# A change to a kernel

A Trainium2 kernel in Tile. Each change is traced through the code before it is run; then its result is given, and at the end why.

## The inputs

From the reference program:

~~~python
D_MODEL = 1024
BATCH = 1
SEQ = 1024
DEPTH = 2
N_MEM = 256
X_HEADS = 4
X_HEAD_DIM = 128
X_WIDTH = X_HEADS * X_HEAD_DIM
MLA_HEADS = 12
QK_NOPE = 128
QK_ROPE = 64
V_HEAD = 128
Q_LORA = 384
KV_LORA = 256
ROPE_THETA = 10000.0
MIX_WIDTH = MLA_HEADS * V_HEAD
INNER = MIX_WIDTH + X_WIDTH
RWKV_HEAD = 64
RWKV_HEADS = MIX_WIDTH // RWKV_HEAD
DECAY_LORA = 64
ICLR_LORA = 64
GN_EPS = 64e-5
NORM_EPS = 1e-6
Q_BLOCK = 128
N_MIXERS = 2
N_MLA = (DEPTH + 1) // 2
N_RWKV = DEPTH // 2
MLA_IN = Q_LORA + KV_LORA + QK_ROPE + X_WIDTH + INNER
RWKV_SHIFT = 3 * MIX_WIDTH + DECAY_LORA + ICLR_LORA
RWKV_IN = RWKV_SHIFT + X_WIDTH + INNER
kernel_name = 'hybrid_mla_rwkv7_memxattn_gated'
_first_inputs = setup_inputs
_narrow_inputs = setup_inputs
~~~

The reference program's inputs, by name, type and shape:

~~~text
x: float32 [1, 1024, 1024]
mem: float32 [1, 256, 1024]
positions: int32 [1, 1024]
norm_g: float32 [2, 1024]
mem_norm_g: float32 [2, 1024]
w_mem_kv: float32 [2, 1024, 1024]
w_in_mla: float32 [1, 1024, 3264]
mla_q_norm_g: float32 [1, 384]
mla_kv_norm_g: float32 [1, 256]
mla_w_uq: float32 [1, 384, 2304]
mla_w_ukv: float32 [1, 256, 3072]
w_in_rwkv: float32 [1, 1024, 7296]
rwkv_mu: float32 [1, 4736]
rwkv_w0: float32 [1, 1536]
rwkv_w2: float32 [1, 64, 1536]
rwkv_a0: float32 [1, 1536]
rwkv_a2: float32 [1, 64, 1536]
rwkv_k_k: float32 [1, 1536]
rwkv_k_a: float32 [1, 1536]
rwkv_r_k: float32 [1, 1536]
rwkv_gn_w: float32 [1, 1536]
rwkv_gn_b: float32 [1, 1536]
w_out: float32 [2, 2048, 1024]
final_g: float32 [1024]
~~~

## The kernel

This version passes the check below.

~~~python
from contextlib import ExitStack
import numpy as np
import concourse.bass as bass
from concourse import mybir
F32 = mybir.dt.float32
F32R = mybir.dt.float32r
BF16 = mybir.dt.bfloat16
I32 = mybir.dt.int32
AF = mybir.ActivationFunctionType
ALU = mybir.AluOpType
AX = mybir.AxisListType
PSUM = bass.MemoryType.PSUM
DRAM = bass.MemoryType.DRAM
P = 128
T = 512
S = 1024
D = 1024
NH = 12
C0 = float(np.exp(-0.5))
ATT_SCALE = float(192.0 ** -0.5)
MEM_SCALE = float(128.0 ** -0.5)
NEG = -1.0e30
TWO_PI = 6.283185307179586
HALF_PI = 1.5707963267948966
RC1 = 6.28125
RC2 = float(np.float32(round((TWO_PI - RC1) * 2.0**21) / 2.0**21))
RC3 = float(np.float32(TWO_PI - RC1 - RC2))
CI, CONES, CB, CB64, CAM, CU, CMASK, CCOL = 0, 128, 256, 384, 512, 768, 1024, 1152
NCST = CCOL + 8
PNG, PMG, PFG, PQG, PKVG, PMU, PW0 = 0, 16, 32, 40, 43, 45, 82
PA0, PKK, PKA, PRK, PGW, PGB = PW0 + 12, PW0 + 24, PW0 + 36, PW0 + 48, PW0 + 60, PW0 + 72
NPRM = PW0 + 84
def interleave(*gens):
    live = [[0, n, g] for g, n in gens]
    while live:
        it = min(live, key=lambda x: (x[0] + 1) / x[1])
        it[0] += 1
        if next(it[2], "end") == "end":
            live.remove(it)
class Build:
    def __init__(self, tc, A, st):
        self.tc, self.nc, self.A = tc, tc.nc, A
        self.n = 0
        pool = lambda name, bufs, **kw: st.enter_context(tc.tile_pool(name=name, bufs=bufs, **kw))
        self.const = pool("const", 1)
        self.wp = pool("w", 2)
        self.ws = pool("ws", 4)
        self.smp = pool("sm", 4)
        self.heap = pool("heap", 65)
        self.mmp = pool("mmp", 2, space=PSUM)
        self.dram = pool("dram", 1, space=DRAM)
        self.ysp = [None, None]
        dt = lambda s: self.dram.tile([P, T], F32, tag=s, name=s)
        self.mkd = [[dt(f"mk{l}{i}") for i in range(2)] for l in range(2)]
        self.mvd = [[dt(f"mv{l}{i}") for i in range(2)] for l in range(2)]
        self.carry = [self.dram.tile([P, P], F32, tag=f"cr{p}", name=f"cr{p}") for p in range(NH)]
        self.setup()
    def name(self, s):
        self.n += 1
        return f"{s}_{self.n}"
    def g(self, shape=(P, T), dt=F32, s="g"):
        return self.heap.tile(list(shape), dt, tag="g", name=self.name(s))
    def c(self, shape, dt, s):
        return self.const.tile(list(shape), dt, tag=s, name=s)
    def setup(self):
        nc, A = self.nc, self.A
        self.cst = self.c([P, NCST], F32, "cst")
        nc.sync.dma_start(self.cst[:], A["cst"])
        self.prm = self.c([P, NPRM], F32, "prm")
        nc.sync.dma_start(self.prm[:], A["prm"])
        self.ident = self.cst[:, CI : CI + P]
        self.ones = self.cst[:, CONES : CONES + P]
        self.bones = self.cst[:, CB : CB + P]
        self.b64 = self.cst[:, CB64 : CB64 + P]
        self.col = lambda i: self.cst[:, CCOL + i : CCOL + i + 1]
        self.eps_n = self.col(1)
        self.eps_g = self.col(2)
        self.omu = self.c([P, 37], F32, "omu")
        nc.vector.tensor_scalar(self.omu[:], self.prm[:, PMU : PMU + 37], -1.0, 1.0, ALU.mult, ALU.add)
        self.oka = self.c([P, 12], F32, "oka")
        nc.vector.tensor_scalar(self.oka[:], self.prm[:, PKA : PKA + 12], -1.0, 1.0, ALU.mult, ALU.add)
    def pc(self, i):
        return self.prm[:, i : i + 1]
    def split(self, hi, lo, src):
        self.nc.scalar.copy(hi, src)
        self.nc.vector.tensor_sub(lo, src, hi.bitcast(F32))
    def split_scaled(self, src, scale, s):
        hi, lo = self.g(dt=F32R, s=s + "h"), self.g(dt=F32R, s=s + "l")
        self.nc.scalar.activation(hi[:], src, AF.Copy, scale=scale)
        self.nc.vector.scalar_tensor_tensor(lo[:], src, scale, hi[:].bitcast(F32), ALU.mult, ALU.subtract)
        return hi, lo
    def split_g(self, src, s):
        hi, lo = self.g(dt=F32R, s=s + "h"), self.g(dt=F32R, s=s + "l")
        self.split(hi[:], lo[:], src)
        return hi, lo
    def weights(self, src, cols=1024):
        nc = self.nc
        raw = self.wp.tile([P, 1024], F32, tag="wr", name=self.name("wr"))
        nc.sync.dma_start(raw[:, :cols], src)
        res = []
        for c in range(0, cols, T):
            n = min(T, cols - c)
            hi = self.ws.tile([P, T], F32R, tag="wh", name=self.name("wh"))
            lo = self.ws.tile([P, T], F32R, tag="wl", name=self.name("wl"))
            nc.scalar.copy(hi[:, :n], raw[:, c : c + n])
            nc.gpsimd.tensor_sub(lo[:, :n], raw[:, c : c + n], hi[:, :n].bitcast(F32))
            res.append((hi, lo))
        return res
    def mm3(self, ps, a, b, start, stop):
        mm = self.nc.tensor.matmul
        mm(ps, a[0], b[0], start=start, stop=False)
        mm(ps, a[0], b[1], start=False, stop=False)
        mm(ps, a[1], b[0], start=False, stop=stop)
    def mmt(self):
        return self.mmp.tile([P, T], F32, tag="mm", name=self.name("mm"))
    def gemm(self, ps, w, x, K, cw=128):
        per = T // cw
        for k in range(K):
            hi, lo = w[k // per]
            o = (k % per) * cw
            self.mm3(ps, (hi[:, o : o + cw], lo[:, o : o + cw]), x[k], k == 0, k == K - 1)
    def squares(self, acc, x, N=T):
        nc = self.nc
        if acc is None:
            acc = self.g(s="sqa")
            nc.scalar.activation(acc[:, :N], x, AF.Square)
        else:
            sq = self.g(s="sqb")
            nc.scalar.activation(sq[:, :N], x, AF.Square)
            nc.vector.tensor_add(acc[:, :N], acc[:, :N], sq[:, :N])
        return acc
    def rstd(self, acc, width, aux, N=T):
        nc = self.nc
        ps = aux()
        nc.tensor.matmul(ps[:, :N], self.ones, acc[:, :N], start=True, stop=True)
        std = self.g(s="std")
        nc.scalar.activation(std[:, :N], ps[:, :N], AF.Sqrt, bias=self.eps_n, scale=1.0 / width)
        r = self.g(s="rstd")
        nc.vector.reciprocal(r[:, :N], std[:, :N])
        return r
    def normed(self, x, gcol, r, N=T):
        t = self.g(s="nrm")
        self.nc.vector.scalar_tensor_tensor(t[:, :N], x, self.pc(gcol), r[:, :N], ALU.mult, ALU.mult)
        return t
    def mem_kv(self, l, aux):
        nc, A = self.nc, self.A
        raw = []
        for i in range(4):
            t = self.g(s="memr")
            nc.sync.dma_start(t[:], A["memT"][:, i * T : (i + 1) * T])
            raw.append(t)
        half = lambda k: raw[k // 2][:, (k % 2) * 256 : (k % 2) * 256 + 256]
        acc = None
        for k in range(8):
            acc = self.squares(acc, half(k), 256)
        r = self.rstd(acc, D, aux, 256)
        ms = []
        for i in range(4):
            t = self.g(s="mn")
            for j in range(2):
                k = 2 * i + j
                nc.vector.scalar_tensor_tensor(
                    t[:, j * 256 : j * 256 + 256], half(k), self.pc(PMG + l * 8 + k), r[:, :256], ALU.mult, ALU.mult
                )
            hi, lo = self.split_g(t[:], "m")
            for j in range(2):
                ms.append((hi[:, j * 256 : j * 256 + 256], lo[:, j * 256 : j * 256 + 256]))
        mk, mv = [], []
        for h in range(4):
            if h % 2 == 0:
                mk.append(self.g([P, 2, 256], s="mk"))
            w = self.weights(A["wmk"][l, h])
            ps = self.mmt()
            self.gemm(ps[:, :256], w, ms, 8)
            nc.scalar.copy(mk[-1][:, h % 2, :], ps[:, :256])
        for cb in range(2):
            ws = self.weights(A["wmv"][l, cb, 0]) + self.weights(A["wmv"][l, cb, 1])
            ps = self.mmt()
            for mb in range(2):
                for k in range(8):
                    hi, lo = ws[k // 2]
                    o = (k % 2) * 256
                    m = tuple(x[:, mb * P : mb * P + P] for x in ms[k])
                    self.mm3(
                        ps[:, mb * 256 : mb * 256 + 256], m, (hi[:, o : o + 256], lo[:, o : o + 256]), k == 0, k == 7
                    )
            t = self.g(s="mv")
            nc.scalar.copy(t[:], ps[:])
            mv.append(t)
        for i, t in enumerate(mk):
            nc.sync.dma_start(self.mkd[l][i][:].rearrange("p (h m) -> p h m", h=2), t[:])
        for i, t in enumerate(mv):
            nc.sync.dma_start(self.mvd[l][i][:], t[:])
    def softmax(self, segs, out=None):
        nc = self.nc
        sm = self.smp.tile([P, 8], F32, tag="sm", name=self.name("sm"))
        n = len(segs)
        for i, (ps, own, _) in enumerate(segs):
            nc.vector.tensor_reduce(sm[:, i : i + 1], ps[:, :own], AX.X, ALU.max, negate=True)
        if n > 1:
            nc.vector.tensor_tensor(out=sm[:, 0:1], in0=sm[:, 0:1], in1=sm[:, 1:2], op=ALU.min)
        out = out or [self.g(s="p") for _ in segs]
        for i, (p, (ps, own, full)) in enumerate(zip(out, segs)):
            nc.scalar.activation(p[:, :own], ps[:, :own], AF.Exp, bias=sm[:, 0:1], accum_out=sm[:, 2 + i : 3 + i])
            if own < full:
                nc.gpsimd.memset(p[:, own:full], 0.0)
        if n > 1:
            nc.vector.tensor_tensor(out=sm[:, 2:3], in0=sm[:, 2:3], in1=sm[:, 3:4], op=ALU.add)
        nc.vector.reciprocal(sm[:, 4:5], sm[:, 2:3])
        for p, (ps, own, _) in zip(out, segs):
            nc.vector.tensor_scalar_mul(p[:, :own], p[:, :own], sm[:, 4:5])
        return out
    def mem_attn(self, l, h, q, s_tile, pt_tile, o_tile):
        nc = self.nc
        raw = self.g(s="mkr")
        nc.sync.dma_start(raw[:, :256], self.mkd[l][h // 2][:, h % 2 * 256 : h % 2 * 256 + 256])
        src = self.mvd[l][h // 2][:].rearrange("p (b c) -> p b c", b=2)[:, :, h % 2 * P : h % 2 * P + P]
        nc.sync.dma_start(raw[:, 256:].rearrange("p (b c) -> p b c", b=2), src)
        k = self.g(dt=F32R, s="mks")
        self.split(k[:, :256], k[:, 256:], raw[:, :256])
        k = (k[:, :256], k[:, 256:])
        v = self.g([P, 2, 2, P], F32R, s="mvs")
        self.split(v[:, 0], v[:, 1], raw[:, 256:].rearrange("p (b c) -> p b c", b=2))
        pr = []
        for j in range(4):
            ps = s_tile()
            self.mm3(ps[:, :256], (q[0][:, j * P : j * P + P], q[1][:, j * P : j * P + P]), k, True, True)
            if j % 2 == 0:
                p = self.g(s="mp")
            pr.append(p[:, j % 2 * 256 : j % 2 * 256 + 256])
            self.softmax([(ps, 256, 256)], [pr[j]])
        ps_o = o_tile()
        for mb in range(2):
            pt = pt_tile()
            for j in range(4):
                nc.tensor.transpose(pt[:, j * P : j * P + P], pr[j][:, mb * P : mb * P + P], self.ident)
            hl = self.split_g(pt[:], "mpt")
            self.mm3(ps_o[:], (v[:, 0, mb, :], v[:, 1, mb, :]), (hl[0][:], hl[1][:]), mb == 0, mb == 1)
        return ps_o
    def out_proj(self, l, hf, xin, keep):
        nc, A = self.nc, self.A
        ys = []
        for k in range(16):
            t = self.g(s="yr")
            nc.sync.dma_start(t[:], self.ysp[l][k][hf][:])
            ys.append(self.split_g(t[:], "y"))
        acc = None
        for m in range(8):
            xr = self.g(s="xr")
            nc.sync.dma_start(xr[:], xin(m, hf))
            ws = self.weights(A["wo"][l, m, 0]) + self.weights(A["wo"][l, m, 1])
            ps = self.mmt()
            self.gemm(ps[:], ws, [(a[:], b[:]) for a, b in ys], 16)
            nc.vector.tensor_add(xr[:], ps[:], xr[:])
            keep(m, xr)
            acc = self.squares(acc, xr[:])
        return acc
    def norm_split(self, load, acc, gcol, aux):
        r = self.rstd(acc, D, aux)
        out = []
        for k in range(8):
            hi, lo = self.split_g(self.normed(load(k)[:], gcol + k, r)[:], "xn")
            out.append((hi[:], lo[:]))
        return out
    def layer0(self):
        nc, A, tc = self.nc, self.A, self.tc
        with ExitStack() as st:
            pool = lambda name, bufs, **kw: st.enter_context(tc.tile_pool(name=name, bufs=bufs, **kw))
            lp = pool("l0", 1)
            psb = pool("l0b", 6, space=PSUM)
            b_tile = lambda: psb.tile([P, T], F32, tag="b", name=self.name("b"))
            tl = lambda shape, dt, s: lp.tile(list(shape), dt, tag=s, name=s)
            self.mem_kv(0, b_tile)
            xn = []
            for hf in range(2):
                xs = []
                for k in range(8):
                    t = self.g(s="x")
                    nc.sync.dma_start(t[:], A["xT"][k * P : k * P + P, hf * T : hf * T + T])
                    xs.append(t)
                acc = None
                for t in xs:
                    acc = self.squares(acc, t[:])
                xn.append(self.norm_split(lambda k: xs[k], acc, PNG, b_tile))
            cos, sin = tl([P, S], F32, "cos"), tl([P, S], F32, "sin")
            for hf in range(2):
                pi = self.heap.tile([P, T], I32, tag="g", name=self.name("pos"))
                nc.sync.dma_start(pi[:], A["pos"][:, hf * T : hf * T + T].broadcast_to([P, T]))
                ang, n = self.g(s="ang"), self.g(s="rn")
                nc.vector.tensor_copy(ang[:], pi[:])
                nc.vector.tensor_scalar_mul(ang[:], ang[:], self.col(0))
                nc.vector.tensor_scalar_mul(n[:], ang[:], 1.0 / TWO_PI)
                ni = self.heap.tile([P, T], I32, tag="g", name=self.name("ni"))
                nc.vector.tensor_copy(ni[:], n[:])
                nc.vector.tensor_copy(n[:], ni[:])
                for rc in (RC1, RC2, RC3):
                    nc.vector.scalar_tensor_tensor(ang[:], n[:], -rc, ang[:], ALU.mult, ALU.add)
                for sg in (1.0, -1.0):
                    nc.vector.tensor_scalar(n[:], ang[:], sg, TWO_PI / 2, ALU.mult, ALU.is_gt)
                    nc.vector.scalar_tensor_tensor(ang[:], n[:], -sg * TWO_PI, ang[:], ALU.mult, ALU.add)
                nc.vector.tensor_scalar(ang[:], ang[:], 3.1415925, -3.1415925, ALU.min, ALU.max)
                sl = slice(hf * T, hf * T + T)
                nc.scalar.activation(sin[:, sl], ang[:], AF.Sin)
                nc.vector.tensor_scalar_mul(sin[:, sl], sin[:, sl], self.col(4))
                nc.vector.scalar_tensor_tensor(n[:], ang[:], -1.0, ang[:], ALU.mult, ALU.max)
                nc.scalar.activation(cos[:, sl], n[:], AF.Sin, bias=self.col(3), scale=-1.0)
            def proj(i, evict):
                w = self.weights(A["wu0"][i])
                for hf in range(2):
                    ps = self.mmt()
                    self.gemm(ps[:], w, xn[hf], 8)
                    evict(hf, ps)
            def lora(i0, n, gcol, tag, alloc):
                raw = [[None] * n for _ in range(2)]
                for i in range(n):
                    def ev(hf, ps, i=i):
                        t = self.g(s="c")
                        nc.scalar.copy(t[:], ps[:])
                        raw[hf][i] = t
                    proj(i0 + i, ev)
                res = []
                for hf in range(2):
                    acc = None
                    for t in raw[hf]:
                        acc = self.squares(acc, t[:])
                    r = self.rstd(acc, n * P, b_tile)
                    res.append([])
                    for i in range(n):
                        t = self.normed(raw[hf][i][:], gcol + i, r)
                        hi, lo = (alloc(f"{tag}{x}{hf}{i}") for x in "hl")
                        self.split(hi[:], lo[:], t[:])
                        res[hf].append((hi, lo))
                return res
            def rope(ps, hf, scale=1.0):
                sl = slice(hf * T, hf * T + T)
                q, sw, t = self.g(s="rq"), self.g(s="rs"), self.g(s="rt")
                nc.scalar.activation(q[:], ps[:], AF.Copy, scale=scale)
                for b in range(4):
                    nc.sync.dma_start(sw[32 * b : 32 * b + 32, :], q[32 * (b ^ 1) : 32 * (b ^ 1) + 32, :])
                nc.vector.tensor_mul(t[:], q[:], cos[:, sl])
                nc.gpsimd.tensor_mul(sw[:], sw[:], sin[:, sl])
                nc.vector.tensor_add(t[:], t[:], sw[:])
                return t
            idb, msk = tl([P, P], BF16, "idb"), tl([P, P], BF16, "msk")
            nc.vector.tensor_copy(idb[:], self.ident)
            nc.vector.tensor_copy(msk[:], self.cst[:, CMASK : CMASK + P])
            self.ysp[0] = [[self.dram.tile([P, T], F32, tag=f"y0_{k}_{hf}", name=f"y0_{k}_{hf}") for hf in range(2)] for k in range(16)]
            gsp = [[self.dram.tile([P, T], F32, tag=f"g0_{k}_{hf}", name=f"g0_{k}_{hf}") for hf in range(2)] for k in range(16)]
            gates = {}
            def gate(m):
                def ev(hf, ps):
                    t = self.g(s="sg")
                    nc.scalar.activation(t[:], ps[:], AF.Silu)
                    if m < 12:
                        nc.sync.dma_start(gsp[m][hf][:], t[:])
                    else:
                        gates[m, hf] = t
                proj(10 + m, ev)
            for h in range(4):
                gate(12 + h)
                qs = [None, None]
                def ev_q(hf, ps):
                    qs[hf] = self.split_scaled(ps[:], MEM_SCALE, "qm")
                proj(6 + h, ev_q)
                for hf in range(2):
                    q = (qs[hf][0][:], qs[hf][1][:])
                    po = self.mem_attn(0, h, q, b_tile, b_tile, b_tile)
                    y = self.g(s="y")
                    nc.vector.tensor_mul(y[:], po[:], gates[12 + h, hf][:])
                    nc.sync.dma_start(self.ysp[0][12 + h][hf][:], y[:])
            cq = lora(0, 3, PQG, "cq", lambda s: tl([P, T], F32R, s))
            ckv = lora(3, 2, PKVG, "ckv", lambda s: self.g(dt=F32R, s=s))
            kr = []
            def ev_kr(hf, ps):
                kr.append(self.split_g(rope(ps, hf)[:], "kr"))
            proj(5, ev_kr)
            for m in range(12):
                gate(m)
            c_at = lambda c, hf: [(t[0][:], t[1][:]) for t in c[hf]]
            heads = [dict() for _ in range(NH)]
            def project(h):
                hp, hd = h // 2, heads[h]
                if h % 2 == 0:
                    w = self.weights(A["wuq"][12 + hp], 384)
                    hd["qr"], heads[h + 1]["qr"] = [], []
                    for hf in range(2):
                        ps = self.mmt()
                        self.gemm(ps[:], w, c_at(cq, hf), 3)
                        t = rope(ps, hf, ATT_SCALE)
                        a, b = self.g(dt=F32R, s="qsa"), self.g(dt=F32R, s="qsb")
                        nc.scalar.copy(a[0:64, :], t[0:64, :])
                        nc.scalar.copy(b[64:128, :], t[64:128, :])
                        nc.vector.tensor_sub(a[64:128, :], t[0:64, :], a[0:64, :].bitcast(F32))
                        nc.vector.tensor_sub(b[0:64, :], t[64:128, :], b[64:128, :].bitcast(F32))
                        hd["qr"].append(a)
                        heads[h + 1]["qr"].append(b)
                        yield
                hd["qn"], hd["kn"] = [], []
                w = self.weights(A["wuq"][h], 384)
                for hf in range(2):
                    ps = self.mmt()
                    self.gemm(ps[:], w, c_at(cq, hf), 3)
                    hd["qn"].append(self.split_scaled(ps[:], ATT_SCALE, "qn"))
                    yield
                w = self.weights(A["wkn"][h], 256)
                for hf in range(2):
                    ps = self.mmt()
                    self.gemm(ps[:], w, c_at(ckv, hf), 2)
                    hd["kn"].append(self.split_g(ps[:], "kn"))
                    yield
                if h % 2 == 0:
                    w = self.weights(A["wv"][hp], 512)[0]
                    hd["v"] = heads[h + 1]["v"] = []
                    for tb in range(4):
                        ps = self.mmt()
                        for j in range(2):
                            t0 = (tb % 2 * 2 + j) * P
                            for k in range(2):
                                c = ckv[tb // 2][k]
                                self.mm3(
                                    ps[:, j * 256 : j * 256 + 256],
                                    (c[0][:, t0 : t0 + P], c[1][:, t0 : t0 + P]),
                                    (w[0][:, k * 256 : k * 256 + 256], w[1][:, k * 256 : k * 256 + 256]),
                                    k == 0,
                                    k == 1,
                                )
                        hd["v"].append(self.split_g(ps[:], "v"))
                        yield
            def scores(h, gq):
                hd = heads[h]
                hf, nk = gq // 2, (gq + 1) * 256
                mm = nc.tensor.matmul
                res = []
                for j in range(2):
                    q0 = gq % 2 * 256 + j * P
                    own = nk - (1 - j) * P
                    qh, ql = (x[:, q0 : q0 + P] for x in hd["qn"][hf])
                    qs = hd["qr"][hf][:, q0 : q0 + P]
                    segs = []
                    for kh in range((nk + T - 1) // T):
                        k0, n = kh * T, min(T, nk - kh * T)
                        kn = hd["kn"][kh]
                        ps = b_tile()
                        o = ps[:, :n]
                        mm(o, qh, kn[0][:, :n], start=True, stop=False)
                        mm(o, qh, kn[1][:, :n], start=False, stop=False)
                        mm(o, ql, kn[0][:, :n], start=False, stop=False)
                        mm(o, qs, kr[kh][0][:, :n], start=False, stop=False)
                        last = k0 + n == nk
                        mm(o, qs, kr[kh][1][:, :n], start=False, stop=not last)
                        if last:
                            mm(ps[:, own - k0 - P : own - k0], idb[:], msk[:], start=False, stop=True)
                        segs.append((ps, min(n, own - k0), n))
                    res.append(self.softmax(segs))
                return res
            def values(h, gq, pr):
                hd = heads[h]
                nk = (gq + 1) * 256
                if gq % 2 == 0:
                    hd["gt"], hd["y"] = self.g(s="gt"), self.g(s="y")
                    nc.sync.dma_start(hd["gt"][:], gsp[h][gq // 2][:])
                po = b_tile()
                for kb2 in range(nk // 256):
                    pt = b_tile()
                    for i in range(2):
                        for j in range(2):
                            o, kb = i * 256 + j * P, kb2 * 2 + i
                            src = pr[j][kb // 4][:, kb % 4 * P : kb % 4 * P + P]
                            nc.tensor.transpose(pt[:, o : o + P], src, self.ident)
                    hl = self.split_g(pt[:], "pt")
                    for i in range(2):
                        kb = kb2 * 2 + i
                        v = hd["v"][kb // 2]
                        o = (kb % 2) * 256 + h % 2 * P
                        self.mm3(
                            po[:, :256],
                            (v[0][:, o : o + P], v[1][:, o : o + P]),
                            (hl[0][:, i * 256 : i * 256 + 256], hl[1][:, i * 256 : i * 256 + 256]),
                            kb == 0,
                            kb == nk // P - 1,
                        )
                sl = slice(gq % 2 * 256, gq % 2 * 256 + 256)
                nc.vector.tensor_mul(hd["y"][:, sl], po[:, :256], hd["gt"][:, sl])
                if gq % 2 == 1:
                    nc.sync.dma_start(self.ysp[0][h][gq // 2][:], hd["y"][:])
            def attend():
                tasks = [(h, gq) for h in range(NH) for gq in range(4)]
                pr = scores(*tasks[0])
                for i, t in enumerate(tasks):
                    nxt = scores(*tasks[i + 1]) if i + 1 < len(tasks) else None
                    yield
                    values(*t, pr)
                    pr = nxt
                    yield
            for _ in project(0):
                pass
            for _ in project(1):
                pass
            att = attend()
            for h in range(NH):
                nxt = project(h + 2) if h + 2 < NH else iter(())
                for i in range(8):
                    next(att)
                    next(nxt, None)
                for _ in nxt:
                    pass
    def layer1(self, x1, accs):
        nc, A, tc = self.nc, self.A, self.tc
        with ExitStack() as st:
            pool = lambda name, bufs, **kw: st.enter_context(tc.tile_pool(name=name, bufs=bufs, **kw))
            lp = pool("l1", 1)
            ip = pool("l1i", 1)
            psa = pool("l1a", 2, space=PSUM)
            psb = pool("l1b", 1, space=PSUM)
            psc = pool("l1c", 2, space=PSUM)
            psy = pool("l1y", 1, space=PSUM)
            a_tile = lambda: psa.tile([P, T], F32, tag="a", name=self.name("a"))
            b_tile = lambda: psb.tile([P, T], F32, tag="b", name=self.name("b"))
            c_tile = lambda: psc.tile([P, T], F32, tag="c", name=self.name("c"))
            y_tile = lambda: psy.tile([P, T], F32, tag="y", name=self.name("y"))
            tl = lambda shape, dt, s: lp.tile(list(shape), dt, tag=s, name=s)
            rmask = tl([P, T], F32, "rmask")
            nc.gpsimd.memset(rmask[:], 1.0)
            nc.gpsimd.memset(rmask[:].rearrange("p (c t) -> p c t", t=64)[:, :, 0:1], 0.0)
            prev = tl([P, 37], F32, "prev")
            nc.vector.memset(prev[:], 0.0)
            ARs = [tl([P, 8, 256], F32, f"AR{i}") for i in range(3)]
            XTs = [tl([P, 8, 64], F32, f"XT{i}") for i in range(2)]
            U2 = tl([P, 4, P], F32, "U2")
            for t in ARs + XTs + [U2]:
                nc.gpsimd.memset(t[:], 0.0)
            self.ysp[1] = [[self.dram.tile([P, T], F32, tag=f"y1_{k}_{hf}", name=f"y1_{k}_{hf}") for hf in range(2)] for k in range(16)]
            am = self.cst[:, CAM : CAM + 256]
            env = dict(rmask=rmask, am=am, ip=ip, a_tile=a_tile, b_tile=b_tile, c_tile=c_tile, y_tile=y_tile)
            xns, twa = [None, None], tl([P, T], F32, "twa")
            items = [dict(AR=ARs[i % 3], XT=XTs[i % 2], U2=U2, p=i % NH, hf=i // NH, twa=twa) for i in range(2 * NH)]
            def proj(i, hf):
                w = self.weights(A["wu1"][i])
                ps = self.mmt()
                self.gemm(ps[:], w, xns[hf], 8)
                return ps
            def shifted(i, hf):
                ps = proj(i, hf)
                t = self.g(s="u")
                nc.scalar.activation(t[:], ps[:], AF.Copy, scale=self.omu[:, i : i + 1])
                mu = self.pc(PMU + i)
                nc.vector.scalar_tensor_tensor(t[:, 1:], ps[:, : T - 1], mu, t[:, 1:], ALU.mult, ALU.add)
                pv = prev[:, i : i + 1]
                nc.vector.scalar_tensor_tensor(t[:, 0:1], pv, mu, t[:, 0:1], ALU.mult, ALU.add)
                if hf == 0:
                    nc.vector.tensor_copy(pv, ps[:, T - 1 :])
                return t
            def begin(hf):
                def load(k):
                    t = self.g(s="x1")
                    nc.sync.dma_start(t[:], x1(k, hf))
                    return t
                xns[hf] = self.norm_split(load, accs[hf], PNG + 8, a_tile)
            def low_rank(hf):
                wa = shifted(36, hf)
                nc.scalar.activation(twa[0:64, :], wa[0:64, :], AF.Tanh)
                nc.vector.tensor_copy(twa[64:128, :], wa[64:128, :])
            def gate(m, hf):
                ps = proj(41 + m, hf)
                sg = self.g(s="sg")
                nc.scalar.activation(sg[:], ps[:], AF.Silu)
                return sg
            def gated(m, hf, mix, sg):
                nc.vector.tensor_mul(sg[:], mix, sg[:])
                nc.sync.dma_start(self.ysp[1][m][hf][:], sg[:])
            def project(i):
                d = items[i]
                for j, n in enumerate("rkv"):
                    d[n] = shifted(12 * j + d["p"], d["hf"])
                    yield
            def early_gates(*its):
                for i in its:
                    items[i]["sg"] = gate(items[i]["p"], items[i]["hf"])
                    yield
            def scan(i):
                d = items[i]
                if "sg" not in d:
                    d["sg"] = gate(d["p"], d["hf"])
                    yield
                yield from self.scan(d, env)
                gated(d["p"], d["hf"], d["y"][:], d["sg"])
                yield
            def mem_head(h, hf):
                ps = proj(37 + h, hf)
                q = self.split_scaled(ps[:], MEM_SCALE, "qm")
                yield
                sg = gate(12 + h, hf)
                yield
                po = self.mem_attn(1, h, (q[0][:], q[1][:]), a_tile, a_tile, y_tile)
                gated(12 + h, hf, po[:], sg)
            def memory():
                self.mem_kv(1, a_tile)
                yield
            N = 2 * NH
            stages = [(project, 4), (lambda i: self.prep(items[i], env), 18), (lambda i: self.invert(items[i], env), 13), (scan, 13)]
            extra = {1: [(memory(), 1)]}
            for h in range(4):
                extra.setdefault(8 + h, []).append((mem_head(h, 0), 4))
                extra.setdefault(N - 1 + h, []).append((mem_head(h, 1), 4))
            extra[11].append((early_gates(9, 10, 11), 4))
            begin(0)
            low_rank(0)
            for step in range(N + 3):
                if step == NH:
                    begin(1)
                gens = []
                for i, (f, n) in reversed(list(enumerate(stages))):
                    if 0 <= step - i < N:
                        gens.append((f(step - i), n))
                interleave(*gens, *extra.get(step, []))
                if step == NH:
                    low_rank(1)
    def prep(self, d, env):
        p, r, k, v, AR = (d[x] for x in ("p", "r", "k", "v", "AR"))
        twa = d["twa"]
        rmask, am, a_tile = (env[x] for x in ("rmask", "am", "a_tile"))
        nc = self.nc
        mm = nc.tensor.matmul
        V, G, ACT = nc.vector, nc.gpsimd, nc.scalar
        ck = lambda t: t[:].rearrange("p (c t) -> p c t", t=64)
        w2 = self.wp.tile([P, P], F32, tag="w2", name=self.name("w2"))
        nc.sync.dma_start(w2[:], self.A["w2a2"][:, p * P : p * P + P])
        sig, a = self.g(s="sig"), self.g(s="a")
        ps = a_tile()
        mm(ps[:], w2[0:64, :], twa[0:64, :], start=True, stop=True)
        ACT.activation(sig[:], ps[:], AF.Sigmoid, bias=self.pc(PW0 + p))
        ps = a_tile()
        mm(ps[:], w2[64:128, :], twa[64:128, :], start=True, stop=True)
        ACT.activation(a[:], ps[:], AF.Sigmoid, bias=self.pc(PA0 + p))
        yield
        sq = self.g(s="sq")
        ACT.activation(sq[:], k[:], AF.Square, scale=self.pc(PKK + p))
        ps = a_tile()
        mm(ps[:], self.bones, sq[:], start=True, stop=True)
        V.tensor_scalar_max(sq[:], ps[:], 1e-24)
        ACT.activation(sq[:], sq[:], AF.Sqrt)
        V.reciprocal(sq[:], sq[:])
        yield
        kk = sq
        V.scalar_tensor_tensor(kk[:], k[:], self.pc(PKK + p), sq[:], ALU.mult, ALU.mult)
        rk = self.g(s="rk")
        V.tensor_scalar(rk[:], a[:], self.pc(PKA + p), self.oka[:, p : p + 1], ALU.mult, ALU.add)
        G.tensor_mul(k[:], rk[:], k[:])
        G.tensor_mul(a[:], a[:], kk[:])
        yield
        V.scalar_tensor_tensor(rk[:], r[:], self.pc(PRK + p), k[:], ALU.mult, ALU.mult)
        ps = a_tile()
        mm(ps[:], self.bones, rk[:], start=True, stop=True)
        bonus = rk
        V.tensor_mul(bonus[:], ps[:], v[:])
        yield
        L, Dm, Dx = self.g(s="L"), self.g(s="Dm"), sig
        V.tensor_tensor_scan(L[:], rmask[:], sig[:], 0.0, ALU.mult, ALU.add)
        mid = ck(L)[:, :, 31:32]
        V.tensor_tensor(out=ck(Dm), in0=ck(L), in1=mid.broadcast_to([P, 8, 64]), op=ALU.subtract)
        G.tensor_sub(Dx[:], Dm[:], sig[:])
        f = self.smp.tile([P, 16], F32, tag="f", name=self.name("f"))
        dend = ck(Dm)[:, :, 63:64].rearrange("p c o -> p (c o)")
        lmid = mid.rearrange("p c o -> p (c o)")
        V.tensor_tensor(out=f[:, 0:7], in0=dend[:, 0:7], in1=lmid[:, 1:8], op=ALU.add)
        V.tensor_copy(f[:, 7:8], dend[:, 7:8])
        V.tensor_copy(f[:, 8:9], lmid[:, 0:1])
        ACT.activation(f[:, 0:9], f[:, 0:9], AF.Exp, scale=-C0)
        ACT.activation(L[:], Dm[:], AF.Exp, scale=-C0)
        ACT.activation(Dx[:], Dx[:], AF.Exp, scale=-C0)
        ACT.activation(Dm[:], Dm[:], AF.Exp, scale=C0)
        yield
        BK = [self.g([P, 4, P], s="BK") for _ in range(2)]
        SAV, BKT, AM = [], [], []
        for hd in range(2):
            rows, c0 = slice(hd * 64, hd * 64 + 64), hd * 64
            V.scalar_tensor_tensor(AR[rows, :, c0 : c0 + 64], ck(kk)[rows], -1.0, ck(Dx)[rows], ALU.mult, ALU.mult)
            V.tensor_mul(AR[rows, :, 128 + c0 : 128 + c0 + 64], ck(r)[rows], ck(L)[rows])
        for i in range(2):
            cs = slice(i * 4, i * 4 + 4)
            V.tensor_mul(BK[i][:, :, 0:64], ck(a)[:, cs], ck(Dm)[:, cs])
            V.tensor_mul(BK[i][:, :, 64:128], ck(k)[:, cs], ck(Dm)[:, cs])
        yield
        ps = a_tile()
        for i in range(4):
            nc.tensor.transpose(ps[:, i * P : i * P + P], v[:, i * P : i * P + P], self.ident)
        pv = ps[:].rearrange("p (c f) -> p c f", f=P)
        for i in range(2):
            SAV.append(self.g([P, 4, P], s="SAV"))
            sv = SAV[i][64:128].rearrange("p (c two) f -> p c two f", two=2)
            ACT.copy(sv[:, :, 0, :], pv[0:64, 2 * i : 2 * i + 2, :])
            ACT.copy(sv[:, :, 1, :], pv[64:128, 2 * i : 2 * i + 2, :])
        for i in range(2):
            yield
            ps = a_tile()
            for j in range(4):
                nc.tensor.transpose(ps[:, j * P : j * P + P], BK[i][:, j, :], self.ident)
            BKT.append(self.g([P, 4, P], s="BKT"))
            ACT.copy(BKT[i][:].rearrange("p c f -> p (c f)"), ps[:])
        yield
        for i in range(4):
            yield
            ps = a_tile()
            for j in range(2):
                c = 2 * i + j
                mm(ps[:, j * 256 : j * 256 + 256], BK[c // 4][:, c % 4, :], AR[:, c, :], start=True, stop=True)
            AM.append(self.g([P, 2, 256], s="AM"))
            V.tensor_tensor(
                out=AM[i][:], in0=ps[:].rearrange("p (c f) -> p c f", f=256),
                in1=am.unsqueeze(1).broadcast_to([P, 2, 256]), op=ALU.mult,
            )
        yield
        sysd = self.dram.tile([2, 16, 32, 32], F32, tag=f"sys{p % 2}", name=self.name("sysd"))
        inv = self.g([P, 16, 32], s="inv")
        A21 = inv[0:32]
        for b in range(2):
            for i in range(4):
                src = AM[i][32 * b : 32 * b + 32, :, 0:128].rearrange("p c (h t) -> p c h t", h=2)
                dst = sysd[b, 4 * i : 4 * i + 4].rearrange("(c h) r t -> r c h t", h=2)
                for c in range(2):
                    nc.sync.dma_start(dst[:, c], src[:, c, :, 32 * b : 32 * b + 32])
        for i in range(4):
            src = AM[i][0:32, :, 0:128].rearrange("p c (h t) -> p c h t", h=2)
            ACT.copy(A21[:, 4 * i : 4 * i + 4, :].rearrange("p (c h) t -> p c h t", h=2), src[:, :, :, 32:64])
        d.update(f=f, SAV=SAV, BKT=BKT, AM=AM, bonus=bonus, inv=inv, sysd=sysd)
    def invert(self, d, env):
        XT, U2, inv, sysd = (d[x] for x in ("XT", "U2", "inv", "sysd"))
        A21 = inv[0:32]
        ip, b_tile = env["ip"], env["b_tile"]
        nc = self.nc
        mm = nc.tensor.matmul
        V, G, ACT = nc.vector, nc.gpsimd, nc.scalar
        As = ip.tile([P, 32, 32], F32, tag="As", name=self.name("As"))
        nc.sync.dma_start(
            As[:].rearrange("p a b -> p (a b)"),
            sysd[:].rearrange("b s r t -> (b s) (r t)").unsqueeze(1).broadcast_to([32, 4, 1024]),
        )
        U = ip.tile([P, 32, 8], F32, tag="U", name=self.name("U"))
        tmp = ip.tile([P, 32, 8], F32, tag="tmp", name=self.name("tmp"))
        E = V
        E.tensor_copy(U[:].rearrange("p a b -> p (a b)"), self.cst[:, CU : CU + 256])
        for u in range(31, 0, -1):
            if u % 4 == 0:
                yield
            i0 = u // 4
            n = 8 - i0
            E.tensor_tensor(
                out=tmp[:, 0:u, 0:n], in0=As[:, 0:u, u : u + 1].broadcast_to([P, u, n]),
                in1=U[:, u : u + 1, i0:8].broadcast_to([P, u, n]), op=ALU.mult,
            )
            E.tensor_tensor(out=U[:, 0:u, i0:8], in0=U[:, 0:u, i0:8], in1=tmp[:, 0:u, 0:n], op=ALU.add)
        yield
        Uc = [inv[32:64], inv[64:96]]
        for ih in range(2):
            yield
            ps = b_tile()
            for i in range(4):
                nc.tensor.transpose(ps[0:32, i * P : i * P + P], U[:, :, ih * 4 + i], self.ident)
            for b in range(2):
                src = ps[0:32, :].rearrange("p (i s c) -> p i s c", i=4, c=4)[:, :, b * 16 : b * 16 + 16, :]
                dst = Uc[b][:, :, ih * 16 : ih * 16 + 16].rearrange("p s (i c) -> p i s c", c=4)
                ACT.copy(dst, src)
        yield
        X1 = self.g([32, 16, 32], s="X1")
        V.transpose(X1[:].rearrange("p a b -> p (a b)"), Uc[0].rearrange("p a b -> p (a b)"))
        for q in range(4):
            V.tensor_copy(
                U2[32 * q : 32 * q + 32, :, 32 * q : 32 * q + 32],
                Uc[1].rearrange("p (g q) t -> p g q t", q=4)[:, :, q, :],
            )
        for hd in range(2):
            r0 = hd * 64
            for b in range(2):
                V.tensor_copy(
                    XT[r0 + 32 * b : r0 + 32 * b + 32, :, 32 * b : 32 * b + 32],
                    Uc[b].rearrange("p (c h) t -> p c h t", h=2)[:, :, hd, :],
                )
        ps = b_tile()
        for g4 in range(4):
            mm(
                ps[:, g4 * P : g4 * P + P],
                A21[:, 4 * g4 : 4 * g4 + 4, :].rearrange("p s t -> p (s t)"),
                X1[:, 4 * g4 : 4 * g4 + 4, :].rearrange("p s t -> p (s t)"),
                start=True, stop=True,
            )
        yield
        M1 = self.g([P, 4, 32], s="M1")
        for q in range(4):
            ACT.copy(
                M1[32 * q : 32 * q + 32], ps[32 * q : 32 * q + 32, :].rearrange("p (g f) -> p g f", f=P)[:, :, 32 * q : 32 * q + 32]
            )
        ps = b_tile()
        for g4 in range(4):
            mm(ps[0:32, g4 * P : g4 * P + P], M1[:, g4, :], U2[:, g4, :], start=True, stop=True)
        for hd in range(2):
            src = ps[0:32, :].rearrange("p (c h t) -> p c h t", h=2, t=32)
            ACT.copy(XT[hd * 64 : hd * 64 + 32, :, 32:64], src[:, :, hd, :])
    def scan(self, d, env):
        p, hf, AR, XT, f, SAV, BKT, AM, bonus = (d[x] for x in ("p", "hf", "AR", "XT", "f", "SAV", "BKT", "AM", "bonus"))
        c_tile, y_tile = env["c_tile"], env["y_tile"]
        nc = self.nc
        mm = nc.tensor.matmul
        V, G, ACT = nc.vector, nc.gpsimd, nc.scalar
        ck = lambda t: t[:].rearrange("p (c t) -> p c t", t=64)
        S0 = self.g([P, 4, P], s="S0")
        cur = S0[:, 0, :]
        if hf == 0:
            G.memset(cur, 0.0)
        else:
            nc.sync.dma_start(cur, self.carry[p][:])
            V.tensor_scalar_mul(cur, cur, f[:, 8:9])
        yT = self.g(s="yT")
        for i in range(2):
            py = y_tile()
            for j in range(4):
                c = i * 4 + j
                AMc = AM[c // 2][:, c % 2, :]
                pg = c_tile()
                mm(pg[:, :P], AMc[64:128, 0:P], SAV[i][64:128, j, :], start=True, stop=False)
                mm(pg[:, :P], AR[:, c, 0:P], cur, start=False, stop=True)
                gm = self.smp.tile([P, P], F32, tag="gm", name=self.name("gm"))
                V.tensor_mul(gm[:], pg[:, :P], self.bones)
                pa = c_tile()
                mm(pa[0:64, :P], XT[:, c, :], gm[:], start=True, stop=True)
                V.tensor_copy(SAV[i][0:64, j, :], pa[0:64, :P])
                pn = c_tile()
                mm(pn[:, :P], BKT[i][:, j, :], SAV[i][:, j, :], start=True, stop=True)
                o = j * P
                mm(py[:, o : o + P], cur, AR[:, c, P:256], start=True, stop=False)
                mm(py[:, o : o + P], SAV[i][:, j, :], AMc[:, P:256], start=False, stop=True)
                fc = f[:, c : c + 1]
                sc = self.smp.tile([P, P], F32, tag="sc", name=self.name("sc"))
                ACT.activation(sc[:], cur, AF.Copy, scale=fc)
                cur = S0[:, (c + 1) % 4, :]
                V.scalar_tensor_tensor(cur, pn[:, :P], fc, sc[:], ALU.mult, ALU.add)
                if c == 7 and hf == 0:
                    nc.sync.dma_start(self.carry[p][:], cur)
                yield
            for hd in range(2):
                rows = slice(hd * 64, hd * 64 + 64)
                ACT.copy(
                    ck(yT)[rows, i * 4 : i * 4 + 4], py[rows, :].rearrange("p (c f) -> p c f", f=P)[:, :, hd * 64 : hd * 64 + 64]
                )
        ps = y_tile()
        mm(ps[:], self.b64, yT[:], start=True, stop=True)
        V.tensor_sub(yT[:], yT[:], ps[:])
        ys = self.g(s="ys")
        ACT.activation(ys[:], yT[:], AF.Square)
        ps = y_tile()
        mm(ps[:], self.b64, ys[:], start=True, stop=True)
        ACT.activation(ys[:], ps[:], AF.Sqrt, bias=self.eps_g)
        V.reciprocal(ys[:], ys[:])
        G.tensor_mul(yT[:], yT[:], ys[:])
        V.tensor_scalar(yT[:], yT[:], self.pc(PGW + p), self.pc(PGB + p), ALU.mult, ALU.add)
        G.tensor_add(yT[:], yT[:], bonus[:])
        d["y"] = yT
def trunk(tc, A):
    with ExitStack() as st:
        b = Build(tc, A, st)
        nc = b.nc
        b.layer0()
        x1d = [[b.dram.tile([P, T], F32, tag=f"x1_{m}_{hf}", name=f"x1_{m}_{hf}") for hf in range(2)] for m in range(8)]
        xT = lambda m, hf: A["xT"][m * P : m * P + P, hf * T : hf * T + T]
        x1 = lambda m, hf: x1d[m][hf][:]
        spill = lambda hf: lambda m, t: nc.sync.dma_start(x1(m, hf), t[:])
        accs = [b.out_proj(0, hf, xT, spill(hf)) for hf in range(2)]
        b.layer1(x1, accs)
        for hf in range(2):
            xs = [None] * 8
            acc = b.out_proj(1, hf, x1, xs.__setitem__)
            r = b.rstd(acc, D, b.mmt)
            for m, x in enumerate(xs):
                t = b.normed(x[:], PFG + m, r)
                nc.sync.dma_start(A["out"][m * P : m * P + P, hf * T : hf * T + T], t[:])
def host_constants():
    f = np.float32
    c = np.zeros((P, NCST), f)
    i = np.arange(P)
    c[:, CI : CI + P] = np.eye(P)
    c[:, CONES : CONES + P] = 1.0
    blk = (i[:, None] // 64 == i[None, :] // 64).astype(f)
    c[:, CB : CB + P] = blk
    c[:, CB64 : CB64 + P] = blk / 64
    s, t = i % 64, i % 64
    c[:, CAM : CAM + P] = s[:, None] < t[None, :]
    c[:, CAM + P : CAM + 256] = s[:, None] <= t[None, :]
    u = np.zeros((P, 32, 8), f)
    for p in range(P):
        for n in range(8):
            u[p, 4 * n + p % 4, n] = 1.0
    c[:, CU : CU + 256] = u.reshape(P, 256)
    c[:, CMASK : CMASK + P] = np.where(i[None, :] > i[:, None], f(NEG), f(0))
    freq = np.power(10000.0, (-np.arange(0, 64, 2, dtype=f) / f(64)).astype(np.float64)).astype(f)
    c[:, CCOL] = np.tile(freq, 4)
    c[:, CCOL + 1] = 1e-6
    c[:, CCOL + 2] = 64e-5
    c[:, CCOL + 3] = HALF_PI
    c[:, CCOL + 4] = np.where(i % 64 < 32, -1.0, 1.0)
    return c
def layout(inp):
    a = {k: np.asarray(v) for k, v in inp.items()}
    con = np.ascontiguousarray
    def blocks(w, cw=128):
        K, N = w.shape[0] // P, w.shape[1] // cw
        return con(w.reshape(K, P, N, cw).transpose(2, 1, 0, 3).reshape(N, P, K * cw))
    d = {}
    d["xT"] = con(a["x"][0].T)
    d["memT"] = con(a["mem"][0].T.reshape(8, P, 256).transpose(1, 0, 2).reshape(P, 2048))
    d["pos"] = con(a["positions"].reshape(1, S))
    eo = np.concatenate([np.arange(0, 64, 2), np.arange(1, 64, 2)])
    w = a["w_in_mla"][0]
    cols = np.concatenate([np.arange(640), 640 + eo, 640 + eo, np.arange(704, 3264)])
    d["wu0"] = blocks(w[:, cols])
    w = a["mla_w_uq"][0].reshape(384, NH, 192)
    nope = w[:, :, :128].reshape(384, NH * P)
    rope = w[:, :, 128:][:, :, eo].reshape(384, NH * 64)
    d["wuq"] = blocks(np.concatenate([nope, rope], axis=1))
    w = a["mla_w_ukv"][0].reshape(256, NH, 256)
    d["wkn"] = blocks(w[:, :, :128].reshape(256, NH * P))
    d["wv"] = blocks(w[:, :, 128:].reshape(256, NH * P), 256)
    wm = a["w_mem_kv"]
    d["wmk"] = np.stack([blocks(wm[l][:, :512]) for l in range(2)])
    d["wmv"] = con(np.stack([blocks(wm[l][:, 512:], 256) for l in range(2)]).reshape(2, 2, P, 2, 1024).transpose(0, 1, 3, 2, 4))
    wo = np.stack([blocks(a["w_out"][l]) for l in range(2)])
    d["wo"] = con(wo.reshape(2, 8, P, 2, 1024).transpose(0, 1, 3, 2, 4))
    d["wu1"] = blocks(a["w_in_rwkv"][0])
    d["w2a2"] = con(np.concatenate([a["rwkv_w2"][0], a["rwkv_a2"][0]], axis=0))
    vecs = [a["norm_g"][0], a["norm_g"][1], a["mem_norm_g"][0], a["mem_norm_g"][1], a["final_g"], a["mla_q_norm_g"][0],
            a["mla_kv_norm_g"][0], a["rwkv_mu"][0]]
    vecs += [a["rwkv_" + n][0] for n in ("w0", "a0", "k_k", "k_a", "r_k", "gn_w", "gn_b")]
    d["prm"] = con(np.concatenate([v.reshape(-1, P).T for v in vecs], axis=1))
    d["cst"] = host_constants()
    return d
def kernel(**inputs):
    import concourse.bacc as bacc
    import concourse.tile as tile
    from concourse.bass_utils import run_bass_kernel_spmd
    nc = bacc.Bacc("TRN2", target_bir_lowering=False, num_devices=1)
    arrays, aps = {}, {}
    for name, a in layout(inputs).items():
        key = f"in_{name}_dram"
        arrays[key] = a
        aps[name] = nc.dram_tensor(key, a.shape, mybir.dt.from_np(a.dtype), kind="ExternalInput").ap()
    aps["out"] = nc.dram_tensor("out_0_dram", (D, S), F32, kind="ExternalOutput").ap()
    with tile.TileContext(nc) as tc:
        trunk(tc, aps)
    r = run_bass_kernel_spmd(nc, [arrays], core_ids=[0])
    return np.ascontiguousarray(r.results[0]["out_0_dram"].T).reshape(1, S, D)
~~~

## The check

Each version is built for the chip and then run in the instruction-level simulator with its race detector on. The run must end, and the outputs must be finite and agree with the reference within bounds. A version can fail by a data race, a semaphore race, a deadlock, NaN or inf, wrong values, a read of memory that it has not written, or a refusal by the build. The simulator fills memory that was never written with NaN and refuses most reads of bytes that still belong to an earlier tile. Tile gives a tile its slot at its first write; tiles of one tag take their slots in the order in which the code first writes them, while other ready work may be reordered; a deadlock over slots is found when the kernel is built.

## Change 1, to the kernel above

~~~diff
--- before.py
+++ after.py
@@ -46,7 +46,7 @@
         self.wp = pool("w", 2)
         self.ws = pool("ws", 4)
         self.smp = pool("sm", 4)
-        self.heap = pool("heap", 65)
+        self.heap = pool("heap", 52)
         self.mmp = pool("mmp", 2, space=PSUM)
         self.dram = pool("dram", 1, space=DRAM)
         self.ysp = [None, None]
~~~

### Trace

1. The diff has one hunk. `self.heap = pool("heap", 65)` becomes `pool("heap", 52)`: tag `"g"` in SBUF drops from 65 slots of [P,512] 4-byte elements to 52. No PSUM bank, semaphore, shape or index is altered. SBUF use shrinks by 13 × 2 KiB per partition, so space cannot be the trouble.

2. Question: do fewer slots corrupt data? Slots are handed out at first write, after the earlier tile is released, and Tile makes the semaphores. Too few slots therefore cause waiting, not overwriting. What matters is whether more than 52 tiles must be alive at one first write.

3. Early layer 0. `xn` keeps 2 halves × 8 × (hi, lo) = 32 tiles. Memory heads add `qs` 4, gates 2, and in `mem_attn` `raw`, `k`, `v`, two `p`, two `hl`, then `y`: about 46 at most. `lora(3, 2, ...)` puts `ckv` (2 × 2 × 2 = 8) on the heap, while `cq` lives in `lp`. The second `ev_kr` reaches 32 + 8 + 2 + three rope tiles + 2 = 47. These fit in 52.

4. Attention, base load. `ckv` 8 and `kr` 4 stay, since later `project` and `scores` calls read them: 12. `project(0)` and `project(1)` leave per head `qr` 2, `qn` 4, `kn` 4, and one shared `hd["v"]` of 4 × (hi, lo) = 8. Total 12 + 20 + 8 = 40.

5. First trips, h = 0, alternating `next(att)` and `next(nxt, None)` with `project(2)`. Trip 1: `scores(0,0)` and `scores(0,1)` write 4 `p`; head 0's `qn[0]` (2) and `qr[0]` (1) end, giving 41; the projection adds `a`, `b`: 43. Trip 2: `values(0,0)` leaves `gt` and `y` and frees 2 `p`, so 43; projection: 45. Trip 3: `scores(0,2)` has `nk` = 768, two segments, 4 `p`: 49; `qn` of head 2: 51.

6. Trip 4: `values(0,1)` wants two `hl` tiles, 53 on paper. Is that already stuck? The hi tile takes slot 52. The first matmul into `po` reads only hi, so `po` can be written, then the next `pt`; its transposes can release the two `p` of (0,1) before lo is placed. So trip 4 may escape by reordering; it is not the proof. Afterwards `p`, `gt`, `y` go: 47, plus the other `qn` pair: 49.

7. Trip 5: `scores(0,3)`. Two `p` for j = 0 make 51; the j = 1 matmuls need only PSUM, then release head 0's last `qn`, `qr`, `kn` (7), and two more `p` fit: 46. Projection `kn`: 48. Trip 6: `values(0,2)` writes `gt`, `hl` 2, then `y`; it peaks near 51 and ends at 46; `kn`: 48. Trip 7: `scores(1,0)` adds 2 `p`: 50; the projection's first `v` pair: 52.

8. Trip 8, `values(0,3, pr)`, inventory: `ckv`/`kr` 12, head 1 10, old `v` 8, heads 2 and 3 `qr` 4, head 2 `qn` 4 and `kn` 4, new `v` 2, `p` of (0,3) 4, `p` of (1,0) 2, `gt` and `y` 2: 52. Then `hl = self.split_g(pt[:], "pt")` asks for slot 53.

9. Can anything release first? The kh = 0 `p` tiles are read again at kb2 = 1, through the next `pt`. That tile's first write follows `po`'s in tag `"b"`, and `po` needs hi. The kh = 1 `p` tiles are read later still. `gt` and `y` end with `po`. Head 1's tiles need later `b_tile` scores, behind the same order. Old `v` is read by these very matmuls, and `ckv`, `kr` and the new head's tiles by later work. Nothing can be released, so the wait closes on itself.

10. The next head is worse. At `values(1,3)`: 12 + heads 2 and 3 at 10 each + two `v` sets 16 + `p` 6 + `gt`/`y` 2 = 56 before any `hl`. Even a miscount of one or two in step 8 leaves the excess. Layer 1 need not be counted.

11. Ranking: the slot cycle on tag `"g"` in layer 0 attention is certain, at the latest in head 1 and by the count already at `values(0,3)`. No race or wrong value precedes it, since a slot shortage only makes a writer wait. The forecast is a deadlock over heap slots, found while building.

Verdict before the run: it deadlocks (chance of passing: 3 in 100).

### Result

The version deadlocked.

~~~text
DeadlockException: Deadlock detected!
Tile U_2436_11328 (needed by I-11330, InstTensorCopy from kernel.py::741) is waiting for a slot of tag 'U' of pool 'l1i' (bufs=1); all of that tag's slots are held by U_2368_10947.
Tile w2_2423_11279 (needed by I-11280, InstDMACopy from kernel.py::627) is waiting for a slot of tag 'w2' of pool 'w' (bufs=2); all of that tag's slots are held by w2_2233_10342, w2_2362_10935.
Tile wh_946_4553 (needed by I-4555, InstTensorCopy from kernel.py::105) is waiting for a slot of tag 'wh' of pool 'ws' (bufs=4); all of that tag's slots are held by wh_793_3874, wh_827_4038, wh_852_4143, wh_915_4422.
Tile wr_998_4774 (needed by I-4775, InstDMACopy from kernel.py::99) is waiting for a slot of tag 'wr' of pool 'w' (bufs=2); all of that tag's slots are held by wr_945_4551, wr_971_4669.
Tile pth_800_3901 (needed by I-3903, InstTensorCopy from kernel.py::85) is waiting for a slot of tag 'g' of pool 'heap' (bufs=52); all of that tag's slots are held by ckvh00_489_2291, ckvh01_492_2297, ckvh10_500_2314, ckvh11_503_2320, ckvl00_490_2292, ckvl01_493_2298, ckvl10_501_2315, ckvl11_504_2321, gt_771_3784, knh_691_3449, knh_694_3460, knh_769_3780, knh_784_3841, knl_692_3450, knl_695_3461, knl_770_3781, knl_785_3842, krh_514_2370, krh_520_2410, krl_515_2371, krl_521_2411, p_758_3733, p_759_3734, p_763_3759, p_764_3760, p_788_3854, p_791_3868, qnh_682_3418, qnh_685_3432, qnh_743_3665, qn [cut]
Tile mm_817_3992 (needed by I-3993, InstMatmult from kernel.py::111) is waiting for a slot of tag 'mm' of pool 'mmp' (bufs=2); all of that tag's slots are held by mm_811_3958, mm_814_3975.
If the tiles on a line above must be live at the same time, raise bufs= for their tag or give some of them another tag.
  line 945, in kernel: with tile.TileContext(nc) as tc:
~~~

## Why change 1 failed

Another version passed the same check. Against the failing version:

~~~diff
--- before.py
+++ after.py
@@ -46,7 +46,7 @@
         self.wp = pool("w", 2)
         self.ws = pool("ws", 4)
         self.smp = pool("sm", 4)
-        self.heap = pool("heap", 52)
+        self.heap = pool("heap", 65)
         self.mmp = pool("mmp", 2, space=PSUM)
         self.dram = pool("dram", 1, space=DRAM)
         self.ysp = [None, None]
@@ -267,8 +267,12 @@
         with ExitStack() as st:
             pool = lambda name, bufs, **kw: st.enter_context(tc.tile_pool(name=name, bufs=bufs, **kw))
             lp = pool("l0", 1)
-            psb = pool("l0b", 6, space=PSUM)
+            psb = pool("l0b", 3, space=PSUM)
+            pst = pool("l0t", 2, space=PSUM)
+            pso = pool("l0o", 1, space=PSUM)
             b_tile = lambda: psb.tile([P, T], F32, tag="b", name=self.name("b"))
+            t_tile = lambda: pst.tile([P, T], F32, tag="pt", name=self.name("pt"))
+            o_tile = lambda: pso.tile([P, T], F32, tag="po", name=self.name("po"))
             tl = lambda shape, dt, s: lp.tile(list(shape), dt, tag=s, name=s)
             self.mem_kv(0, b_tile)
             xn = []
@@ -364,7 +368,7 @@
                 proj(6 + h, ev_q)
                 for hf in range(2):
                     q = (qs[hf][0][:], qs[hf][1][:])
-                    po = self.mem_attn(0, h, q, b_tile, b_tile, b_tile)
+                    po = self.mem_attn(0, h, q, b_tile, t_tile, o_tile)
                     y = self.g(s="y")
                     nc.vector.tensor_mul(y[:], po[:], gates[12 + h, hf][:])
                     nc.sync.dma_start(self.ysp[0][12 + h][hf][:], y[:])
@@ -459,9 +463,9 @@
                 if gq % 2 == 0:
                     hd["gt"], hd["y"] = self.g(s="gt"), self.g(s="y")
                     nc.sync.dma_start(hd["gt"][:], gsp[h][gq // 2][:])
-                po = b_tile()
+                po = o_tile()
                 for kb2 in range(nk // 256):
-                    pt = b_tile()
+                    pt = t_tile()
                     for i in range(2):
                         for j in range(2):
                             o, kb = i * 256 + j * P, kb2 * 2 + i
~~~

The cause is `self.heap = pool("heap", 52)`. Every `self.g(...)` tile shares tag `g`, and layer 0's attention needs more than 52 alive at once.

The stuck tile `pth_800` is the first hi tile of `hl = self.split_g(pt[:], "pt")` in `values(0,3)`. By name counting it follows `p_788` and `p_791` from `scores(1,0)` and the first new `v` pair from `project(2)`.

Live then: `ckv` 8, `kr` 4, head 1's `qr`, `qn`, `kn` 10, old `v` 8, `qr` of heads 2 and 3 4, head 2's `qn` and `kn` 8, new `v` 2, `p` 4 + 2, `gt` and `y` 2. That is 52. The 30 holders printed before the cut all fit this list.

None can be released. The `kh = 0` `p` tiles are read again by the next `pt`, which is first written after `po` in tag `b`; `po` needs `pth_800`. The rule comes from the message (all slots held) and from the stated first-write order. The waits on `mm_817`, `wh_946`, `wr_998`, `w2` and `U` are likely knock-on.

The repair's `self.heap = pool("heap", 65)` cures it: `values(1,3)` asks for 56 plus two `hl` tiles, 58, and the busiest trip of the attention by the same count, `values(1,1)`, for 61 plus two, 63; both fit. The PSUM hunks of the repair are not needed for this: the kernel above passes with 65 slots and tag `b` alone.

On a chip. The build stops while the instructions are being ordered, so no program exists and nothing reaches a chip.

The trace in hindsight. Step 8 decided it: its inventory of 52 and the request for slot 53 in `values(0,3)` agree with the message down to the tile, and step 9 closed the releases correctly. Recounted, trips 1 to 7 end at 43, 45, 51, 49, 48, 48 and 52, as traced. Step 10's 56 for `values(1,3)` also holds: 12 + 20 + 16 + 6 + 2; the build at 52 slots stopped before it. The result settles step 6's doubt: `pth_800` belongs to `values(0,3)`, so trip 4 did escape. The passing version keeps the demand of step 10 but has 65 slots. Layer 1 was left uncounted; the passing run covers it at 65, not at 52.

To carry over. When a change lowers `bufs` of a tag shared by many tiles, list the live tiles at the busiest interleaved trip, add the tiles requested next, and check whether any holder can be released without them.
